# Modulation vectors computed beside the trunk: one merged side stage, four accumulators, per-section readiness counts

A Trainium2 kernel in raw Bass, reviewed for correctness before it was run.

## The reference

~~~python
import math
import jax, jax.numpy as jnp
from jax import lax
import numpy as np
D_MODEL = 1024
BATCH = 1
SEQ = 512
DEPTH = 2
CTX_LEN = 256
GRID_W = 64
EPS = 1e-6
A_HEADS = 4
A_QK_DIM = 64
A_V_DIM = 2 * A_QK_DIM
A_WIDTH = A_HEADS * A_V_DIM
ROPE_FREQS = A_QK_DIM // 4
ROPE_BASE = 10000.0
Q_BLOCK = 128
B_WIDTH = D_MODEL - A_WIDTH
B_GROUPS = 4
B_GROUP_CH = B_WIDTH // B_GROUPS
B_CHUNK = 128
EV_IN = 3 * A_WIDTH + 2 * B_WIDTH
EV_SPLITS = [A_WIDTH, 2 * A_WIDTH, 3 * A_WIDTH, 3 * A_WIDTH + B_WIDTH]
CONV_WIDTH = 31
N_KEYS = 128
N_EXPERTS = N_KEYS * N_KEYS
PEER_HEADS = 8
PEER_KEY_DIM = 128
PEER_TOPK = 16
PEER_TOKEN_BLOCK = 128
N_EVEN = (DEPTH + 1) // 2
N_ODD = DEPTH // 2
kernel_name = "hybrid_diffattn_gmlp_conformer_peer_dit"
def rms_norm(x):
    xf = x.astype(jnp.float32)
    return (xf * lax.rsqrt(jnp.mean(xf * xf, axis=-1, keepdims=True) + EPS)).astype(x.dtype)
def layer_norm(x, g, b):
    xf = x.astype(jnp.float32)
    mu = jnp.mean(xf, axis=-1, keepdims=True)
    var = jnp.mean(jnp.square(xf - mu), axis=-1, keepdims=True)
    return ((xf - mu) * lax.rsqrt(var + EPS)).astype(x.dtype) * g + b
def modulate(h, shift, scale):
    return rms_norm(h) * (1.0 + scale) + shift
def axial_rope(n_tokens):
    rows = n_tokens // GRID_W
    r = jnp.repeat(jnp.arange(rows, dtype=jnp.float32), GRID_W)
    col = jnp.tile(jnp.arange(GRID_W, dtype=jnp.float32), rows)
    inv = ROPE_BASE ** (-jnp.arange(ROPE_FREQS, dtype=jnp.float32) / ROPE_FREQS)
    ang = jnp.stack([r[:, None] * inv, col[:, None] * inv], axis=1)
    return jnp.cos(ang), jnp.sin(ang)
def apply_rope(x, cos, sin):
    xr = x.reshape(x.shape[:-1] + (2, 2, ROPE_FREQS))
    x1, x2 = xr[..., 0, :], xr[..., 1, :]
    cs = cos[None, :, None, None].astype(x.dtype)
    sn = sin[None, :, None, None].astype(x.dtype)
    out = jnp.stack([x1 * cs - x2 * sn, x1 * sn + x2 * cs], axis=-2)
    return out.reshape(x.shape)
def diff_attend(q, k, v, lam):
    s = jnp.einsum('bqhcd,bkhcd->bhcqk', q, k).astype(jnp.float32) * (A_QK_DIM ** -0.5)
    p = jax.nn.softmax(s, axis=-1)
    w = (p[:, :, 0] - lam * p[:, :, 1]).astype(v.dtype)
    return jnp.einsum('bhqk,bkhe->bqhe', w, v)
def spatial_gating(u, v, vn_g, vn_b, sgu_w, sgu_b):
    bsz, n, _ = v.shape
    v = layer_norm(v, vn_g, vn_b).reshape(bsz, n // B_CHUNK, B_CHUNK, B_GROUPS, B_GROUP_CH)
    mixed = jnp.einsum('gpq,bnqgc->bnpgc', sgu_w, v) + sgu_b.T[:, :, None]
    return u * mixed.reshape(bsz, n, B_WIDTH)
def even_mixer(h_lat, h_ctx, ctx_full, lam_init, w_in, w_out, q_gain, k_gain, lam_p, subln_g,
               vn_g, vn_b, sgu_w, sgu_b, cos, sin):
    bsz, n_lat, _ = h_lat.shape
    n_ctx = h_ctx.shape[1]
    lam_f = lam_p.astype(jnp.float32)
    lam = jnp.exp(jnp.sum(lam_f[0] * lam_f[1])) - jnp.exp(jnp.sum(lam_f[2] * lam_f[3])) + lam_init
    def heads(t, n):
        return t.reshape(bsz, n, A_HEADS, 2, A_QK_DIM)
    q, k, v, u, vg = jnp.split(h_lat @ w_in, EV_SPLITS, axis=-1)
    q = apply_rope(rms_norm(heads(q, n_lat)) * q_gain, cos, sin)
    k = apply_rope(rms_norm(heads(k, n_lat)) * k_gain, cos, sin)
    v = v.reshape(bsz, n_lat, A_HEADS, A_V_DIM)
    if ctx_full:
        qc, kc, vc, uc, vgc = jnp.split(h_ctx @ w_in, EV_SPLITS, axis=-1)
    else:
        kc, vc = jnp.split(h_ctx @ w_in[:, A_WIDTH:3 * A_WIDTH], 2, axis=-1)
    kc = rms_norm(heads(kc, n_ctx)) * k_gain
    vc = vc.reshape(bsz, n_ctx, A_HEADS, A_V_DIM)
    k_all = jnp.concatenate([kc, k], axis=1)
    v_all = jnp.concatenate([vc, v], axis=1)
    qb = q.reshape(bsz, n_lat // Q_BLOCK, Q_BLOCK, A_HEADS, 2, A_QK_DIM).swapaxes(0, 1)
    o = lax.map(lambda qi: diff_attend(qi, k_all, v_all, lam), qb)
    o = o.swapaxes(0, 1).reshape(bsz, n_lat, A_HEADS, A_V_DIM)
    def finish(o_att, u_, vg_, n):
        a = (rms_norm(o_att) * subln_g * (1.0 - lam_init)).reshape(bsz, n, A_WIDTH)
        g = spatial_gating(u_, vg_, vn_g, vn_b, sgu_w, sgu_b)
        return jnp.concatenate([a, g], axis=-1) @ w_out
    y_lat = finish(o, u, vg, n_lat)
    y_ctx = None
    if ctx_full:
        qc = rms_norm(heads(qc, n_ctx)) * q_gain
        y_ctx = finish(diff_attend(qc, kc, vc, lam), uc, vgc, n_ctx)
    return y_lat, y_ctx
def conformer_conv(h, pw1_w, pw1_b, dw_w, dw_b, ln_g, ln_b, pw2_w, pw2_b):
    a, g = jnp.split(h @ pw1_w + pw1_b, 2, axis=-1)
    z = a * jax.nn.sigmoid(g)
    pad = CONV_WIDTH // 2
    z = lax.conv_general_dilated(z, dw_w[:, None, :], window_strides=(1,), padding=[(pad, pad)],
                                 dimension_numbers=('NWC', 'WIO', 'NWC'),
                                 feature_group_count=D_MODEL) + dw_b
    z = jax.nn.silu(layer_norm(z, ln_g, ln_b))
    return z @ pw2_w + pw2_b
def peer_ffn(h, wq, keys, w_down, w_up):
    shape = h.shape
    hb = h.reshape(-1, PEER_TOKEN_BLOCK, D_MODEL)
    def block(xb):
        n = xb.shape[0]
        q = (xb @ wq).reshape(n, PEER_HEADS, 2, PEER_KEY_DIM)
        s = jnp.einsum('nhpd,hpkd->nhpk', q, keys).astype(jnp.float32)
        v1, i1 = lax.top_k(s[:, :, 0], PEER_TOPK)
        v2, i2 = lax.top_k(s[:, :, 1], PEER_TOPK)
        cand = (v1[..., :, None] + v2[..., None, :]).reshape(n, PEER_HEADS, PEER_TOPK * PEER_TOPK)
        cidx = (i1[..., :, None] * N_KEYS + i2[..., None, :]).reshape(n, PEER_HEADS, PEER_TOPK * PEER_TOPK)
        top_s, pos = lax.top_k(cand, PEER_TOPK)
        idx = jnp.take_along_axis(cidx, pos, axis=-1)
        g = jax.nn.softmax(top_s, axis=-1).astype(xb.dtype)
        act = jax.nn.gelu(jnp.einsum('nhkd,nd->nhk', w_down[idx], xb), approximate=False)
        return jnp.einsum('nhk,nhkd->nd', g * act, w_up[idx])
    return lax.map(block, hb).reshape(shape)
def setup_inputs(seed: int = 0) -> dict:
    key = jax.random.key(seed)
    ks = iter(jax.random.split(key, 32))
    def nrm(shape, scale):
        return jax.random.normal(next(ks), shape, jnp.float32) * scale
    D = D_MODEL
    return {
        'x': nrm((BATCH, SEQ, D), 1.0),
        'c': nrm((BATCH, D), 1.0),
        'ctx': nrm((BATCH, CTX_LEN, D), 1.0),
        'c_ctx': nrm((D,), 1.0),
        'ada_w': nrm((DEPTH, D, 6 * D), D ** -0.5),
        'ada_b': nrm((DEPTH, 6 * D), 0.02),
        'ev_w_in': nrm((N_EVEN, D, EV_IN), D ** -0.5),
        'ev_w_out': nrm((N_EVEN, A_WIDTH + B_WIDTH, D), (A_WIDTH + B_WIDTH) ** -0.5),
        'ev_q_gain': 1.0 + nrm((N_EVEN, A_QK_DIM), 0.05),
        'ev_k_gain': 1.0 + nrm((N_EVEN, A_QK_DIM), 0.05),
        'ev_lam': nrm((N_EVEN, 4, A_QK_DIM), 0.1),
        'ev_subln_g': 1.0 + nrm((N_EVEN, A_V_DIM), 0.05),
        'ev_vnorm_g': 1.0 + nrm((N_EVEN, B_WIDTH), 0.05),
        'ev_vnorm_b': nrm((N_EVEN, B_WIDTH), 0.02),
        'ev_sgu_w': nrm((N_EVEN, B_GROUPS, B_CHUNK, B_CHUNK), B_CHUNK ** -0.5),
        'ev_sgu_b': 1.0 + nrm((N_EVEN, B_GROUPS, B_CHUNK), 0.05),
        'od_pw1_w': nrm((N_ODD, D, 2 * D), D ** -0.5),
        'od_pw1_b': nrm((N_ODD, 2 * D), 0.02),
        'od_dw_w': nrm((N_ODD, CONV_WIDTH, D), CONV_WIDTH ** -0.5),
        'od_dw_b': nrm((N_ODD, D), 0.02),
        'od_ln_g': 1.0 + nrm((N_ODD, D), 0.05),
        'od_ln_b': nrm((N_ODD, D), 0.02),
        'od_pw2_w': nrm((N_ODD, D, D), D ** -0.5),
        'od_pw2_b': nrm((N_ODD, D), 0.02),
        'peer_wq': nrm((DEPTH, D, PEER_HEADS * 2 * PEER_KEY_DIM), D ** -0.5),
        'peer_keys': nrm((DEPTH, PEER_HEADS, 2, N_KEYS, PEER_KEY_DIM), PEER_KEY_DIM ** -0.5),
        'peer_down': nrm((DEPTH, N_EXPERTS, D), D ** -0.5),
        'peer_up': nrm((DEPTH, N_EXPERTS, D), PEER_HEADS ** -0.5),
    }
def reference(x, c, ctx, c_ctx, ada_w, ada_b, ev_w_in, ev_w_out, ev_q_gain, ev_k_gain, ev_lam,
              ev_subln_g, ev_vnorm_g, ev_vnorm_b, ev_sgu_w, ev_sgu_b, od_pw1_w, od_pw1_b, od_dw_w,
              od_dw_b, od_ln_g, od_ln_b, od_pw2_w, od_pw2_b, peer_wq, peer_keys, peer_down, peer_up):
    cos, sin = axial_rope(x.shape[1])
    last_read = 2 * (N_EVEN - 1)
    silu_c = jax.nn.silu(c)
    silu_cc = jax.nn.silu(c_ctx)
    for l in range(DEPTH):
        sh1, sc1, g1, sh2, sc2, g2 = jnp.split((silu_c @ ada_w[l] + ada_b[l])[:, None, :], 6, axis=-1)
        ctx_live = l < last_read
        if ctx_live:
            csh1, csc1, cg1, csh2, csc2, cg2 = jnp.split(silu_cc @ ada_w[l] + ada_b[l], 6, axis=-1)
        elif l == last_read:
            csh1, csc1 = jnp.split(silu_cc @ ada_w[l, :, :2 * D_MODEL] + ada_b[l, :2 * D_MODEL], 2, axis=-1)
        h = modulate(x, sh1, sc1)
        if l % 2 == 0:
            e = l // 2
            lam_init = 0.8 - 0.6 * math.exp(-0.3 * l)
            y, y_c = even_mixer(h, modulate(ctx, csh1, csc1), ctx_live, lam_init, ev_w_in[e], ev_w_out[e],
                                ev_q_gain[e], ev_k_gain[e], ev_lam[e], ev_subln_g[e], ev_vnorm_g[e],
                                ev_vnorm_b[e], ev_sgu_w[e], ev_sgu_b[e], cos, sin)
        else:
            o = l // 2
            conv_p = (od_pw1_w[o], od_pw1_b[o], od_dw_w[o], od_dw_b[o], od_ln_g[o], od_ln_b[o],
                      od_pw2_w[o], od_pw2_b[o])
            y = conformer_conv(h, *conv_p)
            y_c = conformer_conv(modulate(ctx, csh1, csc1), *conv_p) if ctx_live else None
        x = x + g1 * y
        x = x + g2 * peer_ffn(modulate(x, sh2, sc2), peer_wq[l], peer_keys[l], peer_down[l], peer_up[l])
        if ctx_live:
            ctx = ctx + cg1 * y_c
            ctx = ctx + cg2 * peer_ffn(modulate(ctx, csh2, csc2), peer_wq[l], peer_keys[l],
                                       peer_down[l], peer_up[l])
    return x
_drawn_inputs = setup_inputs
def setup_inputs(seed=0):
    import zlib
    import numpy as np
    out = dict(_drawn_inputs(seed))
    spreads = {}
    factors = {'ev_q_gain': 4.748,
     'ev_k_gain': 4.454,
     'ev_vnorm_b': 3.445,
     'od_pw1_b': 6.762,
     'od_dw_b': 4.88,
     'od_ln_g': 3.077,
     'od_ln_b': 6.589,
     'od_pw2_b': 4.6}
    for name, (base, spread) in spreads.items():
        noise = np.random.default_rng([zlib.crc32(name.encode()), seed]).standard_normal(out[name].shape)
        drawn = base * np.exp(spread * noise) if base else spread * noise
        out[name] = __import__('jax').numpy.asarray(drawn.astype(out[name].dtype))
    for name, factor in factors.items():
        out[name] = (out[name] * factor).astype(out[name].dtype)
    return out
~~~

## The kernel before

This version passed the check below.

Parts that the change does not touch are left out, as marked.

~~~python
from contextlib import ExitStack
import numpy as np
import concourse.bass as bass
from concourse import mybir
F32 = mybir.dt.float32
U32 = mybir.dt.uint32
ALU = mybir.AluOpType
ACT = mybir.ActivationFunctionType
AX = mybir.AxisListType
P = 128
D = 1024
KD = D // P
SEQ = 512
CTX = 256
NB = SEQ // P
NT = (SEQ + CTX) // P
LAYERS = 2
EPS = 1e-6
COLS = 512
HEADS = 4
QK = 64
VD = 128
KEYS = SEQ + CTX
LAM_INIT = 0.8 - 0.6
SCALE = QK ** -0.5
GROUPS = 4
TAPS = 31
PAD = TAPS // 2
N_KEYS = 128
PH = 8
TOPK = 16
SLOTS_PER_BLOCK = PH * TOPK
N_EXPERTS = N_KEYS * N_KEYS
LOW = -3.0e38
RING = 8
GROUP = 2
NG = RING // GROUP
ITERS = SLOTS_PER_BLOCK // RING
ADA_CH = [0, 12]
Q_CH, K_CH, V_CH, U_CH, VG_CH = 24, 25, 26, 27, 28
OUT_CH = 29
PW1_CH = 31
PW2_CH = 35
WQ_CH = [37, 41]
KEY_CH = 45
N_CHUNKS = 46
SH1, SC1, G1, SH2, SC2, G2 = range(6)
class Tile:
    def __init__(self, bank, frees_before, full_after):
        self.bank, self.frees_before, self.full_after = bank, frees_before, full_after
class Chunk:
    def __init__(self, source, buf, landed, cols):
        self.source, self.buf, self.landed, self.cols, self.last_use = source, buf, landed, cols, None
class Stage:
    def __init__(self, kind, layer=None, b=None, name=None, tiles=None, which=None, src=None, dest=None, out_t=None,
                 mods=None, parts=None, first=None, last=None, cost=(0,)):
        self.kind, self.layer, self.b, self.name, self.tiles, self.which = kind, layer, b, name, tiles, which
        self.src, self.dest, self.out_t, self.mods, self.parts = src, dest, out_t, mods, parts
        self.first, self.last = first, last
        self.cost = cost
class Plan:
    DUOS = 3
    BUFS = 2
    EARLY = 2
    def __init__(self):
        self.uses = [0] * (self.DUOS + 1)
        self.fulls = [0] * (self.DUOS + 1)
        self.n = 0
        self.chunks = []
        self.early_chunks = []
        self.landed = [0] * (self.BUFS + self.EARLY)
        self.counts = {}
        self.order = []
    def tile(self, parts=1, early=False):
        d = self.DUOS if early else self.n % self.DUOS
        self.n += not early
        t = Tile(d, self.uses[d], [self.fulls[d] + i + 1 for i in range(parts)])
        self.uses[d] += 1
        self.fulls[d] += parts
        return t
    def chunk(self, source, cols=(0, KD * COLS), early=False):
        line = self.early_chunks if early else self.chunks
        b = self.BUFS + len(line) % self.EARLY if early else len(line) % self.BUFS
        self.landed[b] += 16
        c = Chunk(source, b, self.landed[b], cols)
        line.append(c)
        return c
    def used(self, chunk, tile, part):
        chunk.last_use = (tile.bank, tile.full_after[part])
    def take(self, name, k=1):
        before = self.counts.get(name, 0)
        self.counts[name] = before + k
        return before
    def so_far(self, name):
        return self.counts.get(name, 0)
    def ada(self, layer, sections):
        s = Stage("ada", layer=layer, parts=[], cost=(7, 7, 2) * len(sections))
        for sec in sections:
            chunks = [self.chunk(ADA_CH[layer] + 2 * sec + j, early=sec == SH1) for j in range(2)]
            line = self.tile(2, early=True)
            for j in range(2):
                self.used(chunks[j], line, j)
            s.parts.append((sec, chunks, line, self.tile(early=True), self.take("mod_ready")))
        return s
    def side_ada(self, sections):
        s = Stage("side_ada", parts=[], cost=(1,) * (4 * len(sections) + 3))
        for layer, sec in sections:
            chunks = [self.chunk(ADA_CH[layer] + 2 * sec + j, early=True) for j in range(2)]
            for c in chunks:
                self.take("acc_ready")
                c.last_use = ("acc_ready", self.so_far("acc_ready"))
            s.parts.append((layer, sec, chunks, self.tile(2, early=True), sec in (G1, G2) and layer == 0))
            self.take("row_ready" if s.parts[-1][-1] else "mod_ready")
        return s
    def gate_row(self, layer, sec):
        s = Stage("gate_row", layer=layer, which=sec, cost=(2,))
        s.tile = self.tile()
        s.mods = self.so_far("mod_ready")
        self.take("row_ready")
        return s
    def front_norms(self):
        s = Stage("front_norms", cost=(2, 12))
        s.std = self.take("std_ready")
        s.h = self.take("h_ready", NT)
        s.tile = [self.tile() for _ in range(NT)]
        self.take("ht_ready", NT)
        return s
    def norm(self, src, dest, out_t, mods):
        s = Stage("norm", src=src, dest=dest, out_t=out_t, mods=mods, cost=(2, 4, 3) if dest else (2, 4))
        s.x_updates = self.so_far("x_updated")
        s.topk_before = self.so_far("topk_ready")
        s.mod = self.so_far("mod_ready")
        s.std = self.take("std_ready")
        s.h = self.take("h_ready")
        s.ht = self.take("ht_ready")
        s.tile = self.tile()
        if dest:
            s.back = self.tile()
            s.h2 = self.take("h2_ready")
        return s
    def heads(self, name, tiles, source, beside=None):
        s = Stage("heads", name=name, tiles=tiles, cost=(3.6, 4) * len(tiles) + (2,))
        s.ht = self.so_far("ht_ready")
        s.chunk = self.chunk(source)
        s.proj, s.turn = [None] * len(tiles), [None] * len(tiles)
        for n in range(len(tiles) + 1):
            if n < len(tiles):
                s.proj[n] = self.tile()
            if n:
                s.turn[n - 1] = self.tile()
            if n < len(tiles) and beside:
                beside.proj[n] = self.tile()
        self.used(s.chunk, s.proj[-1], 0)
        s.copied = self.take("qk_copied", len(tiles))
        s.summed = self.take("qk_summed", len(tiles))
        s.std = self.take("std_ready", len(tiles))
        s.turned = self.take("qk_rotated", len(tiles))
        s.done = self.take("qkt_ready", len(tiles))
        return s
    def keys_and_values(self, tiles):
# ... lines 161 to 167 left out
    def gating(self, b):
# ... lines 169 to 171 left out
        s.ut, s.vt, s.mt = self.tile(), self.tile(), self.tile()
# ... lines 173 to 179 left out
    def attend(self, b):
# ... lines 181 to 183 left out
        s.score[0] = [self.tile(2), self.tile(2)]
        for h in range(HEADS):
            if h + 1 < HEADS:
                s.score[h + 1] = [self.tile(2), self.tile(2)]
            s.turn[h], s.out[h] = self.tile(), self.tile()
# ... lines 189 to 197 left out
    def project(self, b, which):
        s = Stage("project", b=b, which=which, cost=(3, 3.6, 3.6, 3.6, 4) if which == "even" else (5, 3.6, 3.6, 4))
        s.rows = self.so_far("row_ready")
        if which == "even":
            s.cat = self.so_far("cat_ready")
            s.turn = self.tile()
# ... lines 204 to 206 left out
        s.tile = self.tile(2)
# ... lines 208 to 211 left out
    def conv_in(self, b):
# ... lines 213 to 215 left out
        s.out = [self.tile() for _ in range(4)]
# ... lines 217 to 221 left out
    def conv(self, b):
        s = Stage("conv", b=b, cost=(5.4,) * len(TAP_RUNS) + (5, 4))
        s.there, s.back = self.tile(), self.tile()
# ... lines 225 to 230 left out
    def select(self, layer, b):
# ... lines 232 to 234 left out
        for half in range(2):
# ... lines 236 to 238 left out
            s.q.append(self.tile(2))
            for j in range(2):
                self.used(wq[j], s.q[half], j)
            s.s.append(self.tile(2))
# ... lines 243 to 262 left out
    def beside(self, layer, b, makers, begun=()):
# ... lines 264 to 270 left out
        for i in range(groups):
            self.order.append((self.gather(layer, b, i, i + 1), 0))
            while at < len(phases) and spent + weight[at] / 2 < total * (i + 1) / (groups - AHEAD):
                spent += weight[at]
                self.order.append(phases[at])
                at += 1
        assert at == len(phases)
        self.run(self.finish(layer, b))
    def later(self):
        order, held, beside = [], [], False
        for s, phase in self.order:
            if s.kind == "gather" and s.last - s.first > 1:
                order += held + [(s, phase)]
                held = []
            elif s.kind == "gather":
                order += [(s, phase)] + held
                held, beside = [], True
            elif beside:
                held.append((s, phase))
            else:
                order.append((s, phase))
        return order + held
AHEAD = 6
SELECT_COST = (5, 5, 5, 4, 4, 4, 3)
ROOM = {"norm": (0, 0, 0), "gating": (1.5, 1.5, 1, 0, 0), "attend": (0,) * 10, "project": (0.5, 1.5, 1.5, 1, 0),
        "select": (1.5, 1.5, 1.5, 1.5) + (0,) * 15}
WITH_KV = 4
TAP_RUNS = [(lo, lo + 2) for lo in range(1, TAPS, 2)]
def phases_of(makers):
    stages = [make() for make in makers]
    phases = [(s, n) for s in stages for n in range(len(s.cost))]
    for late, n, after, m in (("heads", 2, "gating", 1), ("gating", 4, "attend", 0)):
        moved = [item for item in phases if (item[0].kind, item[1]) == (late, n)]
        if moved:
            phases.remove(moved[0])
            at = [(s.kind, k) for s, k in phases].index((after, m))
            phases.insert(at + 1, moved[0])
    return phases
def spread(p, phases, side):
    room = [ROOM[s.kind][n] if s.kind in ROOM else 1 for s, n in phases]
    done, so_far = 0, 0.0
    for item, r in zip(phases, room):
        p.order.append(item)
        so_far += r
        while done < len(side) and done < round(len(side) * so_far / sum(room), 6):
            p.order.append(side[done])
            done += 1
def make_plan():
    p = Plan()
    def ffn_prep(layer, b):
        return [lambda: p.norm(("x", b), ("h2", b % 2), ("one", 0), (layer, SH2)), lambda: p.select(layer, b)]
    def even(b):
        return [lambda: p.norm(("x", b), None, ("one", 0), (0, SH1)), lambda: p.heads("q", [b + CTX // P], Q_CH),
                lambda: p.gating(b), lambda: p.attend(b), lambda: p.project(b, "even")] + ffn_prep(0, b)
    def pointwise(b):
        return [lambda: p.norm(("x", b), None, ("pair", 0), (1, SH1)), lambda: p.norm(("x", b + 1), None, ("pair", 1), (1, SH1)),
                lambda: p.conv_in(b)]
    def odd(b):
        return [lambda: p.conv(b), lambda: p.project(b, "odd")] + ffn_prep(1, b)
    first, norms = p.ada(0, [SH1, SC1]), p.front_norms()
    p.order += [(first, 0), (first, 1), (first, 2), (norms, 0), (first, 3), (first, 4), (first, 5), (norms, 1)]
    p.run(Stage("lam"))
    k, v = p.keys_and_values(list(range(NT)))
    rest = p.side_ada([(0, G1), (0, G2), (0, SH2), (0, SC2)])
    kv = [item for n in range(NT) for item in ((k, 2 * n), (k, 2 * n + 1), (v, 2 * n), (v, 2 * n + 1))] + [(k, 2 * NT)]
    first_block = phases_of(even(0))
    later_mods = p.side_ada([(1, SH1), (1, SC1), (1, G1), (1, SH2), (1, SC2), (1, G2)])
    side = [(s, n) for s in (rest, later_mods) for n in range(len(s.cost))]
    with_kv = len(rest.cost) + WITH_KV
    spread(p, kv, side[:with_kv])
    spread(p, first_block[:-10], side[with_kv:])
    p.order += first_block[-10:-7]
    p.beside(0, 0, even(1), first_block[-7:])
    p.beside(0, 1, even(2))
    p.beside(0, 2, even(3) + pointwise(0))
    p.beside(0, 3, [lambda: p.gate_row(1, G1)] + odd(0))
    p.beside(1, 0, pointwise(2) + [lambda: p.gate_row(1, G2)] + odd(1))
    p.beside(1, 1, odd(2))
    p.beside(1, 2, odd(3))
    p.beside(1, 3, [])
    return p
def trunk_kernel(nc, A, out):
    plan = make_plan()
    with ExitStack() as ctx:
        def sb(name, shape, dt=F32):
            return ctx.enter_context(nc.sbuf_tensor(name, shape, dt))
        def sem(name):
            return ctx.enter_context(nc.semaphore(name))
        x = sb("x", [P, NB, D])
        mod = sb("mod", [P, LAYERS, 6, KD])
        ctx_mod = sb("ctx_mod", [P, 2, KD])
        ada_bias = sb("ada_bias", [P, LAYERS, 6, KD])
        g1_row = sb("g1_row", [P, D])
        g2_row = sb("g2_row", [P, D])
        ring = sb("ring", [P, RING, 2 * D])
        h2 = sb("h2", [P, 2, D])
        kept = sb("kept", [P, 6144])
        weights = sb("weights", [P, Plan.BUFS, KD, COLS])
        arena = sb("arena", [P, 8192])
        ident = sb("ident", [P, P])
# ... lines 371 to 404 left out
        acts = sb("acts", [P, RING])
        diag = sb("diag", [P, RING, P])
        psum = ctx.enter_context(nc.psum_tensor("psum", [P, 4, 2 * COLS], F32))
        ffn_out = psum[:, 3, :]
        store = ring[:].rearrange("p s n -> p (s n)")
        ht_all = store[:, 0:6144].rearrange("p (t k n) -> p t k n", t=NT, k=KD)
        ctx_x = store[:, 6144:8192].rearrange("p (t n) -> p t n", t=CTX // P)
        buffers = [weights[:, i] for i in range(Plan.BUFS)] + [
            store[:, 8192 + i * KD * COLS:8192 + (i + 1) * KD * COLS].rearrange("p (k n) -> p k n", k=KD) for i in range(Plan.EARLY)]
        k_t = kept[:, 0:3072].rearrange("p (h t) -> p h t", h=HEADS)
        v_all = kept[:, 3072:6144].rearrange("p (t n) -> p t n", t=NT)
        ZW = SEQ + 2 * PAD
        z_t = kept[:, 0:KD * ZW].rearrange("p (k t) -> p k t", k=KD)
        def at(start, n):
            return arena[:, start:start + n]
        h_tile = at(0, 1024)
        front_h = [at(t * D, D) for t in range(NT)]
        mod_line = h2[0:2, 1, :]
        mod_acc = [h2[:, 1, i * COLS:(i + 1) * COLS] for i in range(2)]
        h_t = at(1024, 1024).rearrange("p (k n) -> p k n", k=KD)
        q_t = at(2048, 512).rearrange("p (h n) -> p h n", h=HEADS)
        qk_raw, qk_sq, qk_rot = at(2560, 512), at(3072, 512), at(3584, 512)
        u_tile, vn_tile = at(4096, 512), at(4608, 512)
        o_tile, o_sq = at(5120, 512), at(3584, 512)
        cat = at(5632, 1024)
        probs = [[at(0, KEYS), at(1024, KEYS)], [at(4096, KEYS), at(6656, KEYS)]]
        lam_in = at(6144, 4 * QK).rearrange("p (a n) -> p a n", a=4)
        probs_t = at(2560, 768).rearrange("p (t n) -> p t n", t=NT)
        pq_t = at(2048, 2048).rearrange("p (g n) -> p g n", g=2 * PH)
        scores = at(4096, 2048).rearrange("p (g n) -> p g n", g=2 * PH)
        cand = at(6144, 2048).rearrange("p (h n) -> p h n", h=PH)
# ... lines 436 to 449 left out
        landed = [sem(f"chunk_landed{i}") for i in range(Plan.BUFS + Plan.EARLY)]
        full = [sem(f"psum_full{i}") for i in range(Plan.DUOS + 1)]
        free = [sem(f"psum_free{i}") for i in range(Plan.DUOS + 1)]
        act_step, dve_step = sem("act_step"), sem("dve_step")
        S = {n: sem(n) for n in (
# ... lines 455 to 468 left out
        N_PARAMS = 11
# ... lines 470 to 480 left out
        def _(sp):
# ... lines 482 to 484 left out
            def load_chunk(n):
                c = plan.chunks[n]
                if n >= Plan.BUFS:
                    sp.wait_ge(full[plan.chunks[n - Plan.BUFS].last_use[0]], plan.chunks[n - Plan.BUFS].last_use[1])
                lo, hi = c.cols
                sp.dma_start(buffers[c.buf].rearrange("p k n -> p (k n)")[:, 0:hi - lo],
# ... lines 491 to 516 left out
        def _(pool):
            for n, c in enumerate(plan.early_chunks):
                if n >= Plan.EARLY:
                    used = plan.early_chunks[n - Plan.EARLY].last_use
                    pool.wait_ge(S["acc_ready"] if used[0] == "acc_ready" else full[used[0]], used[1])
                pool.dma_start(buffers[c.buf].rearrange("p k n -> p (k n)"), A["chunks"][c.source]).then_inc(landed[c.buf], 16)
            pool.wait_ge(S["acc_ready"], plan.so_far("acc_ready"))
            table = A["experts"]
            def gathers(base, par, lo, hi):
# ... lines 526 to 545 left out
        def _(act):
# ... lines 547 to 551 left out
            def tile_ap(t, n):
                return psum[:, t.bank, 0:n]
            def await_tile(t, part=-1):
                act.wait_ge(full[t.bank], t.full_after[part])
            def evacuate(dst, t, src, name):
                await_tile(t)
# ... lines 558 to 561 left out
            act.activation(cond_silu[:], cond[:], ACT.Silu).then_inc(cond_act, 1)
            def signal(name, ins):
                ins.then_inc(S[name], 1)
            def ada(s):
                for sec, chunks, line, column, modded in s.parts:
                    yield
                    if modded:
                        act.wait_ge(S["mod_ready"], modded)
                    evacuate(mod_line, line, psum[0:2, line.bank, :], "line_ready")
                    yield
                    yield
            def side_ada(s):
                for _ in range(3):
                    yield
                for layer, sec, chunks, t, is_row in s.parts:
                    yield
                    yield
                    if is_row:
                        evacuate(g1_row[:] if sec == G1 else g2_row[:], t, tile_ap(t, D), "row_ready")
                    yield
                    yield
            def front_norms(s):
                act.wait_ge(x_landed, 32)
                act.wait_ge(consts, 3)
                for t in range(NT):
                    src = ctx_x[:, t, :] if t < CTX // P else x[:, t - CTX // P, :]
                    ins = act.activation(front_h[t], src, ACT.Square, accum_out=sumsq[:, t:t + 1])
                step(ins)
                signal("std_ready", act.activation(std[:, 0:NT], sumsq[:, 0:NT], ACT.Sqrt, bias=eps[:], scale=1.0 / D))
                yield
                act.wait_ge(S["mod_ready"], 2)
                for t in range(0, NT, 2):
                    await_tile(s.tile[t])
                    shift, scale = (ctx_mod[:, SH1], ctx_mod[:, SC1]) if t < CTX // P else (mod[:, 0, SH1], mod[:, 0, SC1])
                    for k in range(KD):
                        ins = act.activation(ht_all[:, t, k, :], tile_ap(s.tile[t], D)[:, k * P:(k + 1) * P], ACT.Identity,
                                             bias=shift[:, k:k + 1], scale=scale[:, k:k + 1])
                    step(ins)
                    act.sem_inc(free[s.tile[t].bank], 1)
# ... lines 601 to 613 left out
            def norm(s):
# ... lines 615 to 626 left out
                await_tile(s.tile)
                act.wait_ge(S["mod_ready"], s.mod)
                if s.out_t[0] == "all":
                    dst = ht_all[:, s.out_t[1]]
# ... lines 631 to 679 left out
            def attend(s):
                def exps(h):
                    for c in range(2):
                        t = s.score[h][c]
                        await_tile(t)
                        act.wait_ge(S["max_ready"], s.max + 2 * h + c + 1)
                        step(act.activation(probs[h % 2][c], tile_ap(t, KEYS), ACT.Exp,
                                            bias=neg_peak[:, h % 2, c:c + 1], scale=SCALE,
# ... lines 688 to 773 left out
        def _(dve):
# ... lines 775 to 790 left out
            dve.memset(zero_row[:], 0.0).then_inc(consts, 1)
            dve.memset(ones[:], 1.0).then_inc(consts, 1)
            dve.wait_ge(first_params, 32)
            def front_norms(s):
# ... lines 795 to 800 left out
                for t in range(1, NT, 2):
                    tile = s.tile[t]
                    dve.wait_ge(full[tile.bank], tile.full_after[0])
                    shift, scale = (ctx_mod[:, SH1], ctx_mod[:, SC1]) if t < CTX // P else (mod[:, 0, SH1], mod[:, 0, SC1])
                    for k in range(KD):
# ... lines 806 to 822 left out
            def ada(s):
                for sec, chunks, line, column, modded in s.parts:
                    yield
                    yield
                    dve.wait_ge(full[column.bank], column.full_after[-1])
                    both = tile_ap(column, 2 * KD).rearrange("p (k c) -> p c k", c=2)
                    for dst, c in ((ctx_mod[:, sec, :], 1), (mod[:, s.layer, sec, :], 0)):
                        issue(dve.scalar_tensor_tensor(out=dst, in0=both[:, c, :], scalar=1.0 if sec == SC1 else 0.0,
                                                       in1=ada_bias[:, s.layer, sec, :], op0=ALU.add, op1=ALU.add))
                    settle()
                    dve.sem_inc(free[column.bank], 1)
                    dve.sem_inc(S["mod_ready"], 1)
                    yield
            def side_ada(s):
                def columns(layer, sec, t):
                    dve.wait_ge(full[t.bank], t.full_after[-1])
                    step(dve.scalar_tensor_tensor(out=mod[:, layer, sec, :], in0=tile_ap(t, 2 * KD)[:, 0:2 * KD:2],
                                                  scalar=1.0 if sec in (SC1, SC2) else 0.0, in1=ada_bias[:, layer, sec, :],
                                                  op0=ALU.add, op1=ALU.add))
                    dve.sem_inc(free[t.bank], 1)
                    dve.sem_inc(S["mod_ready"], 1)
                before = None
                for layer, sec, chunks, t, is_row in s.parts:
                    for j in range(2):
                        c = chunks[j]
                        dve.wait_ge(landed[c.buf], c.landed)
                        if before:
                            dve.wait_ge(full[before[2].bank], before[2].full_after[j])
                        for k in range(KD):
                            weight, scale = buffers[c.buf][:, k, :], cond_silu[:, 0, k:k + 1]
                            if k == 0:
                                ins = dve.tensor_scalar(mod_acc[j], weight, scale, None, ALU.mult)
                            else:
                                ins = dve.scalar_tensor_tensor(out=mod_acc[j], in0=weight, scalar=scale, in1=mod_acc[j],
                                                               op0=ALU.mult, op1=ALU.add)
                            step(ins)
                            if k == KD // 2 - 1:
                                yield
                                if j and before and not before[3]:
                                    columns(*before[:3])
                        dve.sem_inc(S["acc_ready"], 1)
                        yield
                    before = (layer, sec, t, is_row)
                yield
                yield
                if not before[3]:
                    columns(*before[:3])
                yield
            def norm(s):
                dve.wait_ge(S["std_ready"], s.std + 1)
                src = ctx_x[:, s.src[1], :] if s.src[0] == "ctx" else x[:, s.src[1], :]
                step(dve.reciprocal(rstd[:, 0:1], std[:, 0:1]))
                signal("h_ready", dve.tensor_scalar(h_tile, src, rstd[:, 0:1], None, ALU.mult))
                yield
            def heads(s):
                for n, tok in enumerate(s.tiles):
                    yield
                    dve.wait_ge(S["qk_copied"], s.copied + n + 1)
                    v8 = qk_raw.rearrange("p (g n) -> p g n", n=QK)
# ... lines 882 to 887 left out
                    if n:
                        t = s.turn[n - 1]
                        dve.wait_ge(full[t.bank], t.full_after[0])
                    if tok < CTX // P:
                        signal("qk_rotated", dve.tensor_tensor(rot, v8, gain, ALU.mult))
# ... lines 893 to 907 left out
            def gating(s):
                for _ in range(3):
                    yield
                t = s.vt
                dve.wait_ge(full[t.bank], t.full_after[0])
                step(dve.bn_stats(stats[:, 0, :], tile_ap(t, 512)))
                signal("var_ready", dve.bn_aggr(meanvar[:], stats[:, 0, :]))
# ... lines 915 to 922 left out
                t = s.mt
                dve.wait_ge(full[t.bank], t.full_after[0])
                for g in range(GROUPS):
                    cols = slice(g * P, (g + 1) * P)
# ... lines 927 to 932 left out
            def attend(s):
                def peaks(h):
                    for c in range(2):
                        t = s.score[h][c]
                        dve.wait_ge(full[t.bank], t.full_after[1])
                        step(dve.tensor_reduce(peak[:, h % 2, c:c + 1], tile_ap(t, KEYS), AX.X, ALU.max))
                        signal("max_ready", dve.tensor_scalar(neg_peak[:, h % 2, c:c + 1], peak[:, h % 2, c:c + 1], -SCALE, None, ALU.mult))
# ... lines 940 to 968 left out
            def project(s):
                for _ in range(len(s.cost) - 1):
                    yield
                t = s.tile
                dve.wait_ge(full[t.bank], t.full_after[-1])
                dve.wait_ge(S["row_ready"], s.rows)
                step(dve.tensor_tensor(h_tile, tile_ap(t, 1024), g1_row[:], ALU.mult))
# ... lines 976 to 978 left out
            def conv_in(s):
# ... lines 980 to 982 left out
                for j in range(4):
                    for _ in range(3):
                        yield
                    if j % 2:
                        t = s.out[j]
                        dve.wait_ge(full[t.bank], t.full_after[0])
                        dve.wait_ge(S["sig_ready"], s.sig + j // 2 + 1)
                        for g in range(4):
# ... lines 991 to 998 left out
            def conv(s):
# ... lines 1000 to 1014 left out
                t = s.there
                dve.wait_ge(full[t.bank], t.full_after[0])
                issue(dve.bn_stats(stats[:, 0, :], tile_ap(t, 1024)[:, 0:512]))
                step(dve.bn_stats(stats[:, 1, :], tile_ap(t, 1024)[:, 512:1024]))
# ... lines 1019 to 1040 left out
            def select(s):
# ... lines 1042 to 1047 left out
                def shares(half):
# ... lines 1049 to 1057 left out
                    settle()
                def numbers(half, side):
                    slots, hot = slice(64 * half, 64 * half + 64), onehot
                    step(dve.tensor_tensor(hot, part_f[:, side, slots, None].to_broadcast([P, 64, TOPK]),
# ... lines 1062 to 1142 left out
        def _(pe):
# ... lines 1144 to 1146 left out
            def turn(t, src, n):
                claim(t)
                for k in range(n):
                    ins = pe.transpose(psum[:, t.bank, k * P:(k + 1) * P], src[:, k * P:(k + 1) * P], ident[:])
                ins.then_inc(full[t.bank], 1)
            def rows(dst, column, start, stop):
                for k in range(KD):
                    ins = pe.matmul(dst[:, k * P:(k + 1) * P], column(k).to_broadcast([P, P]), ident[:], start=start and k % 4 == 0,
                                    stop=stop, skip_group_check=True)
                return ins
            def linear(t, part, left, c, begin=True):
                pe.wait_ge(landed[c.buf], c.landed)
                if part == 0 and begin:
                    claim(t)
                dst = psum[:, t.bank, part * COLS:(part + 1) * COLS]
                for k in range(KD):
                    if k == KD // 2:
                        yield
                    ins = pe.matmul(dst, left[:, k, :], buffers[c.buf][:, k, :], start=k == 0 and begin, stop=k == KD - 1,
                                    skip_group_check=not begin)
                ins.then_inc(full[t.bank], 1)
            def linear_t(t, part, right, c):
                pe.wait_ge(landed[c.buf], c.landed)
                if part == 0:
                    claim(t)
                for g in range(COLS // P):
                    if g == 2:
                        yield
                    dst = psum[:, t.bank, part * COLS + g * P:part * COLS + (g + 1) * P]
                    for k in range(KD):
                        ins = pe.matmul(dst, buffers[c.buf][:, k, g * P:(g + 1) * P], right[:, k, :], start=k == 0, stop=k == KD - 1)
                ins.then_inc(full[t.bank], 1)
            def ada(s):
                pe.wait_ge(cond_act, 1)
                for sec, chunks, line, column, modded in s.parts:
                    for j in range(2):
                        c = chunks[j]
# ... lines 1184 to 1186 left out
                        for k in range(KD):
                            ins = pe.matmul(psum[0:2, line.bank, j * COLS:(j + 1) * COLS], cond_silu[:, :, k], buffers[c.buf][:, k, :],
                                            start=k == 0, stop=k == KD - 1)
                        ins.then_inc(full[line.bank], 1)
                        yield
                    pe.wait_ge(S["line_ready"], modded + 1)
                    claim(column)
                    for k in range(KD):
                        ins = pe.matmul(psum[:, column.bank, 2 * k:2 * k + 2], mod_line[:, k * P:(k + 1) * P], ident[0:2, 0:2],
                                        start=True, stop=True)
                    ins.then_inc(full[column.bank], 1)
                    yield
            def side_ada(s):
                for _ in range(3):
                    yield
                n = s.parts[0][2][0].last_use[1]
                for layer, sec, chunks, t, is_row in s.parts:
                    for j in range(2):
                        pe.wait_ge(S["acc_ready"], n)
                        n += 1
                        if j == 0:
                            claim(t)
                            if is_row:
                                rows(tile_of(t), lambda k: ada_bias[:, layer, sec, k:k + 1], True, False)
                        if is_row:
                            ins = pe.matmul(psum[:, t.bank, j * COLS:(j + 1) * COLS], ones[:], mod_acc[j], start=False, stop=True,
                                            skip_group_check=True)
                        else:
                            for g in range(COLS // P):
                                col = 2 * (j * (COLS // P) + g)
                                ins = pe.matmul(psum[:, t.bank, col:col + 2], mod_acc[j][:, g * P:(g + 1) * P], ones[:, 0:2],
                                                start=True, stop=True)
                        ins.then_inc(full[t.bank], 1)
                        yield
                        yield
            def front_norms(s):
                yield
                for t in range(NT):
                    pe.wait_ge(S["h_ready"], s.h + t + 1)
                    turn(s.tile[t], front_h[t], KD)
                yield
            def lam(s):
                pe.wait_ge(params, 16 * N_PARAMS)
                yield
            def gate_row(s):
                pe.wait_ge(S["mod_ready"], s.mods)
                claim(s.tile)
                rows(tile_of(s.tile), lambda k: mod[:, s.layer, s.which, k:k + 1], True, True).then_inc(full[s.tile.bank], 1)
                yield
            def tile_of(t):
                return psum[:, t.bank, :]
            def norm(s):
                yield
# ... lines 1240 to 1262 left out
            def gating(s):
# ... lines 1264 to 1269 left out
                for g in range(GROUPS):
                    ins = pe.matmul(psum[:, s.mt.bank, g * P:(g + 1) * P], sgu_t[:, g, :], vn_tile[:, g * P:(g + 1) * P],
                                    start=True, stop=True)
                ins.then_inc(full[s.mt.bank], 1)
                yield
            def attend(s):
                pe.wait_ge(S["qkt_ready"], s.qkt)
                pe.wait_ge(S["v_ready"], s.v)
                def score(h):
                    for c in range(2):
# ... lines 1280 to 1282 left out
                        for lo, hi in ((0, COLS), (COLS, KEYS)):
                            pe.matmul(psum[:, t.bank, lo:hi], q_t[r, h, :], k_t[r, h, lo:hi], start=True, stop=True).then_inc(
                                full[t.bank], 1)
                score(0)
                yield
                for h in range(HEADS):
# ... lines 1289 to 1296 left out
                    for kt in range(NT):
                        ins = pe.matmul(psum[:, t.bank, 0:VD], probs_t[:, kt, :], v_all[:, kt, h * VD:(h + 1) * VD],
                                        start=kt == 0, stop=kt == NT - 1)
                    ins.then_inc(full[t.bank], 1)
                    yield
            def project(s):
# ... lines 1303 to 1316 left out
            def conv_in(s):
                pe.wait_ge(S["ht_ready"], s.ht)
                for j in range(4):
# ... lines 1320 to 1322 left out
                    for g in range(COLS // P):
# ... lines 1324 to 1326 left out
                        if g == COLS // P - 1:
                            ins.then_inc(full[t.bank], 1)
                        yield
            def conv(s):
# ... lines 1331 to 1338 left out
            def select(s):
                pe.wait_ge(S["ht_ready"], s.ht)
                for half in range(2):
# ... lines 1342 to 1350 left out
                    for g in range(8):
                        ins = pe.matmul(psum[:, t.bank, g * P:(g + 1) * P], pq_t[:, 8 * half + g, :], keys[:, g * P:(g + 1) * P],
                                        start=True, stop=True)
                        if g % 4 == 3:
                            ins.then_inc(full[t.bank], 1)
                    yield
            def gather(s):
# ... lines 1358 to 1386 left out
def layouts(np_, i):
# ... lines 1388 to 1400 left out
    def blocks(a):
        return a.reshape(NB, P, -1).transpose(1, 0, 2)
    def columns(a):
        return a.reshape(-1, KD, P).transpose(2, 0, 1)
    return {
# ... lines 1406 to 1408 left out
        "iota16": np_.tile(np_.arange(TOPK, dtype=f), (P, 1)),
# ... lines 1410 to 1420 left out
def kernel(**inputs):
# ... lines 1422 to 1426 left out
    for name, a in laid.items():
        a = np.ascontiguousarray(a)
        arrays[f"in_{name}"] = a
        aps[name] = nc.dram_tensor(f"in_{name}", a.shape, mybir.dt.from_np(a.dtype), kind="ExternalInput").ap()
    out = nc.dram_tensor("out_x", (SEQ, D), F32, kind="ExternalOutput").ap()
# ... lines 1432 to 1435 left out
~~~

## The change

The two side stages that build the modulation sections on the vector engine become one ten-section stage. Its accumulators grow from two to four by borrowing `diag`, which the expert phase does not need yet. The tensor engine then runs four phases behind the vector engine, and a section's columns are read two sections later, so neither engine stalls on the other. Norms and gate rows wait for the count of the sections they read, kept in `mod_counts`, rather than for every section planned so far.

~~~diff
--- before.py
+++ after.py
@@ -70,8 +70,9 @@
         self.early_chunks = []
         self.landed = [0] * (self.BUFS + self.EARLY)
         self.counts = {}
         self.order = []
+        self.mod_counts = {}
     def tile(self, parts=1, early=False):
         d = self.DUOS if early else self.n % self.DUOS
         self.n += not early
         t = Tile(d, self.uses[d], [self.fulls[d] + i + 1 for i in range(parts)])
@@ -100,23 +101,25 @@
             line = self.tile(2, early=True)
             for j in range(2):
                 self.used(chunks[j], line, j)
             s.parts.append((sec, chunks, line, self.tile(early=True), self.take("mod_ready")))
+            self.mod_counts[layer, sec] = self.so_far("mod_ready")
         return s
     def side_ada(self, sections):
-        s = Stage("side_ada", parts=[], cost=(1,) * (4 * len(sections) + 3))
+        s = Stage("side_ada", parts=[], cost=(1,) * (4 * len(sections) + 5))
         for layer, sec in sections:
             chunks = [self.chunk(ADA_CH[layer] + 2 * sec + j, early=True) for j in range(2)]
             for c in chunks:
                 self.take("acc_ready")
                 c.last_use = ("acc_ready", self.so_far("acc_ready"))
             s.parts.append((layer, sec, chunks, self.tile(2, early=True), sec in (G1, G2) and layer == 0))
             self.take("row_ready" if s.parts[-1][-1] else "mod_ready")
+            self.mod_counts[layer, sec] = self.so_far("mod_ready")
         return s
     def gate_row(self, layer, sec):
         s = Stage("gate_row", layer=layer, which=sec, cost=(2,))
         s.tile = self.tile()
-        s.mods = self.so_far("mod_ready")
+        s.mods = self.mod_counts[layer, sec]
         self.take("row_ready")
         return s
     def front_norms(self):
         s = Stage("front_norms", cost=(2, 12))
@@ -128,9 +131,9 @@
     def norm(self, src, dest, out_t, mods):
         s = Stage("norm", src=src, dest=dest, out_t=out_t, mods=mods, cost=(2, 4, 3) if dest else (2, 4))
         s.x_updates = self.so_far("x_updated")
         s.topk_before = self.so_far("topk_ready")
-        s.mod = self.so_far("mod_ready")
+        s.mod = max(self.mod_counts[mods], self.mod_counts[mods[0], mods[1] + 1])
         s.std = self.take("std_ready")
         s.h = self.take("h_ready")
         s.ht = self.take("ht_ready")
         s.tile = self.tile()
@@ -293,9 +296,9 @@
 AHEAD = 6
 SELECT_COST = (5, 5, 5, 4, 4, 4, 3)
 ROOM = {"norm": (0, 0, 0), "gating": (1.5, 1.5, 1, 0, 0), "attend": (0,) * 10, "project": (0.5, 1.5, 1.5, 1, 0),
         "select": (1.5, 1.5, 1.5, 1.5) + (0,) * 15}
-WITH_KV = 4
+WITH_KV = 21
 TAP_RUNS = [(lo, lo + 2) for lo in range(1, TAPS, 2)]
 def phases_of(makers):
     stages = [make() for make in makers]
     phases = [(s, n) for s in stages for n in range(len(s.cost))]
@@ -330,16 +333,14 @@
     first, norms = p.ada(0, [SH1, SC1]), p.front_norms()
     p.order += [(first, 0), (first, 1), (first, 2), (norms, 0), (first, 3), (first, 4), (first, 5), (norms, 1)]
     p.run(Stage("lam"))
     k, v = p.keys_and_values(list(range(NT)))
-    rest = p.side_ada([(0, G1), (0, G2), (0, SH2), (0, SC2)])
+    rest = p.side_ada([(0, G1), (0, G2), (0, SH2), (0, SC2), (1, SH1), (1, SC1), (1, G1), (1, SH2), (1, SC2), (1, G2)])
     kv = [item for n in range(NT) for item in ((k, 2 * n), (k, 2 * n + 1), (v, 2 * n), (v, 2 * n + 1))] + [(k, 2 * NT)]
     first_block = phases_of(even(0))
-    later_mods = p.side_ada([(1, SH1), (1, SC1), (1, G1), (1, SH2), (1, SC2), (1, G2)])
-    side = [(s, n) for s in (rest, later_mods) for n in range(len(s.cost))]
-    with_kv = len(rest.cost) + WITH_KV
-    spread(p, kv, side[:with_kv])
-    spread(p, first_block[:-10], side[with_kv:])
+    side = [(rest, n) for n in range(len(rest.cost))]
+    spread(p, kv, side[:WITH_KV])
+    spread(p, first_block[:-10], side[WITH_KV:])
     p.order += first_block[-10:-7]
     p.beside(0, 0, even(1), first_block[-7:])
     p.beside(0, 1, even(2))
     p.beside(0, 2, even(3) + pointwise(0))
@@ -419,9 +420,10 @@
             return arena[:, start:start + n]
         h_tile = at(0, 1024)
         front_h = [at(t * D, D) for t in range(NT)]
         mod_line = h2[0:2, 1, :]
-        mod_acc = [h2[:, 1, i * COLS:(i + 1) * COLS] for i in range(2)]
+        diag_rows = diag[:].rearrange("p s n -> p (s n)")
+        mod_acc = [h2[:, 1, 0:COLS], h2[:, 1, COLS:D], diag_rows[:, 0:COLS], diag_rows[:, COLS:D]]
         h_t = at(1024, 1024).rearrange("p (k n) -> p k n", k=KD)
         q_t = at(2048, 512).rearrange("p (h n) -> p h n", h=HEADS)
         qk_raw, qk_sq, qk_rot = at(2560, 512), at(3072, 512), at(3584, 512)
         u_tile, vn_tile = at(4096, 512), at(4608, 512)
@@ -570,9 +572,9 @@
                     evacuate(mod_line, line, psum[0:2, line.bank, :], "line_ready")
                     yield
                     yield
             def side_ada(s):
-                for _ in range(3):
+                for _ in range(5):
                     yield
                 for layer, sec, chunks, t, is_row in s.parts:
                     yield
                     yield
@@ -833,41 +835,42 @@
                     dve.sem_inc(free[column.bank], 1)
                     dve.sem_inc(S["mod_ready"], 1)
                     yield
             def side_ada(s):
-                def columns(layer, sec, t):
+                def columns(layer, sec, chunks, t, is_row):
+                    if is_row:
+                        return
                     dve.wait_ge(full[t.bank], t.full_after[-1])
                     step(dve.scalar_tensor_tensor(out=mod[:, layer, sec, :], in0=tile_ap(t, 2 * KD)[:, 0:2 * KD:2],
                                                   scalar=1.0 if sec in (SC1, SC2) else 0.0, in1=ada_bias[:, layer, sec, :],
                                                   op0=ALU.add, op1=ALU.add))
                     dve.sem_inc(free[t.bank], 1)
                     dve.sem_inc(S["mod_ready"], 1)
-                before = None
-                for layer, sec, chunks, t, is_row in s.parts:
+                for p, (layer, sec, chunks, t, is_row) in enumerate(s.parts):
+                    if p >= 2:
+                        columns(*s.parts[p - 2])
                     for j in range(2):
-                        c = chunks[j]
+                        c, acc_j = chunks[j], mod_acc[2 * (p % 2) + j]
                         dve.wait_ge(landed[c.buf], c.landed)
-                        if before:
-                            dve.wait_ge(full[before[2].bank], before[2].full_after[j])
+                        if p >= 2:
+                            before = s.parts[p - 2][3]
+                            dve.wait_ge(full[before.bank], before.full_after[j])
                         for k in range(KD):
                             weight, scale = buffers[c.buf][:, k, :], cond_silu[:, 0, k:k + 1]
                             if k == 0:
-                                ins = dve.tensor_scalar(mod_acc[j], weight, scale, None, ALU.mult)
+                                ins = dve.tensor_scalar(acc_j, weight, scale, None, ALU.mult)
                             else:
-                                ins = dve.scalar_tensor_tensor(out=mod_acc[j], in0=weight, scalar=scale, in1=mod_acc[j],
+                                ins = dve.scalar_tensor_tensor(out=acc_j, in0=weight, scalar=scale, in1=acc_j,
                                                                op0=ALU.mult, op1=ALU.add)
                             step(ins)
                             if k == KD // 2 - 1:
                                 yield
-                                if j and before and not before[3]:
-                                    columns(*before[:3])
                         dve.sem_inc(S["acc_ready"], 1)
                         yield
-                    before = (layer, sec, t, is_row)
-                yield
-                yield
-                if not before[3]:
-                    columns(*before[:3])
+                columns(*s.parts[-2])
+                for _ in range(4):
+                    yield
+                columns(*s.parts[-1])
                 yield
             def norm(s):
                 dve.wait_ge(S["std_ready"], s.std + 1)
                 src = ctx_x[:, s.src[1], :] if s.src[0] == "ctx" else x[:, s.src[1], :]
@@ -1196,26 +1199,27 @@
                                         start=True, stop=True)
                     ins.then_inc(full[column.bank], 1)
                     yield
             def side_ada(s):
-                for _ in range(3):
+                for _ in range(5):
                     yield
                 n = s.parts[0][2][0].last_use[1]
-                for layer, sec, chunks, t, is_row in s.parts:
+                for p, (layer, sec, chunks, t, is_row) in enumerate(s.parts):
                     for j in range(2):
+                        acc_j = mod_acc[2 * (p % 2) + j]
                         pe.wait_ge(S["acc_ready"], n)
                         n += 1
                         if j == 0:
                             claim(t)
                             if is_row:
                                 rows(tile_of(t), lambda k: ada_bias[:, layer, sec, k:k + 1], True, False)
                         if is_row:
-                            ins = pe.matmul(psum[:, t.bank, j * COLS:(j + 1) * COLS], ones[:], mod_acc[j], start=False, stop=True,
+                            ins = pe.matmul(psum[:, t.bank, j * COLS:(j + 1) * COLS], ones[:], acc_j, start=False, stop=True,
                                             skip_group_check=True)
                         else:
                             for g in range(COLS // P):
                                 col = 2 * (j * (COLS // P) + g)
-                                ins = pe.matmul(psum[:, t.bank, col:col + 2], mod_acc[j][:, g * P:(g + 1) * P], ones[:, 0:2],
+                                ins = pe.matmul(psum[:, t.bank, col:col + 2], acc_j[:, g * P:(g + 1) * P], ones[:, 0:2],
                                                 start=True, stop=True)
                         ins.then_inc(full[t.bank], 1)
                         yield
                         yield
~~~

## The check

The check is the build for the chip, then a run in the instruction-level simulator with its race detector on. The run must end, and the outputs must be finite and agree with the reference within bounds. The ways it can end:

A. it passes
B. a data race: two accesses to the same memory (SBUF, PSUM or DRAM) that nothing orders, a PSUM bank conflict among them
C. a semaphore race: a wait that different increments can meet, or an increment or clear that is not ordered with a wait and can change what the wait sees
D. deadlock or hang: instructions wait on each other for ever, whether the build finds the cycle, the simulator stops, or the run times out
E. NaN or inf turns up in an output or on the way
F. wrong values: finite, but they differ from the reference by more than the check allows
G. a read of memory that was never written or still holds another tile's data, or an access out of bounds
H. the build refuses the kernel: no space, an operand or instruction that the hardware rules do not allow, or a check of the builder such as low-precision accumulation
I. the chip stops the program with an error

## The review, before the run

**Phase counts.** The plan gives `4 * len(sections) + 5`, which is 45 for ten sections.
- ScalarE and PE yield 5 + 4·10 times.
- VectorE yields 4·10, then 4, then 1.
- All three make 45, so no generator drifts against `plan.order`.

**Deadlock.** The calls, numbered from 0, are:
- VectorE finishes accumulator (p, j) in call 4p+2j+1. PE consumes it in call 4p+2j+5.
- VectorE runs `columns(*s.parts[p - 2])` in call 4p. It needs PE's second half of part p−2, issued in call 4p−1.
- Reuse of the accumulator in calls 4p and 4p+2 needs PE calls 4p−3 and 4p−1.
- PE claims part p's tile in call 4p+5. A column part p−1 is freed by VectorE in call 4p+4, and a row part by ScalarE in call 4p+3.
- At the tail, part 8 is read in call 40, after PE call 39. Part 9 is read in call 44, after PE call 43. PE's claim for part 9 in call 41 follows the free in call 40.

Every dependency points to an earlier call, or to another engine's same call without a cycle (ScalarE call 4p+7 on PE call 4p+7).

**Consumers of the sections.** `mod_ready` reaches 1 and 2 in `ada`. The side stage then gives SH2=3, SC2=4 for layer 0 and SH1=5, SC1=6, G1=7, SH2=8, SC2=9, G2=10 for layer 1. VectorE alone increments it, in part order.
- `norm` takes the larger of its shift and scale counts: 2, 4, 6 or 9. `gate_row` takes 7 or 10. Each covers exactly what is read.
- `WITH_KV = 21` puts calls 0 to 20 inside the key/value phases. Call 20 publishes layer 0's SC2, so the first block's second norm has it.
- Both gate rows are evacuated in ScalarE calls 7 and 11, before `project` needs `row_ready` 2.
- All `mod_counts` keys exist before any norm or gate row is planned.

**Accumulator reuse.** Part p writes `mod_acc[2 * (p % 2) + j]` after `dve.wait_ge(full[before.bank], before.full_after[j])` on part p−2, the last reader of those bytes. PE indexes the same way and waits on `acc_ready` n, starting at 1. `diag` is 8·128 = 1024 fp32 per partition, so two 512-column halves fit exactly.

**`h2[:, 1]` and `diag` against other users.** `mod_line` was last read by PE before the column tile that VectorE awaited in `ada`. Block 1's norm writes `h2[:, 1]` later, from a PE tile issued after the side stage. The gather phase needs the top-k from VectorE, which comes in program order after call 44. That call waited for PE's last read of `diag`. `spread` emits all remaining side items by `select` phase 3, the last phase with room.

**PSUM duo 3.** Side tiles are claimed one at a time against `free`, so PE never writes while VectorE or ScalarE reads. `ffn_out` uses the duo only after the side stage, and the last `columns` read sits at the same point in the order as before.

**Early chunk buffers.** The pool queue waits for the last use of the chunk two back before refilling: `acc_ready` for a side chunk, `full` for the two of `ada`. It waits for the full count of 20 before gathers overwrite the ring.

**Lost ordering from smaller waits.** Later norms no longer wait for all ten sections. Their reads touch only the counted sections. Hazards on `h_t` and `h2` go through PE tiles, not through `mod_ready`.

**Shapes and numerics.** Operand shapes, the product order and the `start` flags are unchanged. Each accumulator starts with a `tensor_scalar` write, so no stale bytes are read. No SBUF is added.

**Least trusted.** This is the borrowing of `diag`, since its gather code and any setup use are not shown. Everything that runs beside gathers must already keep off it, which leaves only setup, and no shown setup line touches it.

Chances: A 88%, B 5%, C 1%, D 2%, E 0.5%, F 2%, G 0.5%, H 0.7%, I 0.3%.

Forecast: A.

## The result

The version passed the check.

## Which parts matter

Each of these was run through the same check:

- the change without its part at lines 1200 to 1217 (from `for _ in range(3):`) of the kernel before: failed with a data race ("RaceCondition: Single-core race (core 0) / WRITE(h2) without proper synchronization with prior op READ(h2) which is PE instruction #168, but this WRITE is only synchronized with PE instructions through #163. / Prior Instruction I-12176 :  PE Matmult wait:S[acc_ready]>=4 out=[dt.float32@psum_set+3584:[[4096, 128], [1, 512]]] in=[dt.float32@h2_set+1536:[[2048, 128], [1, 512]], dt.float32@ones_set:[[128, 128], [1, 128]]] start_tensor_calc=False stop_tensor_calc=True tile_size=(128, 128) tile_position=(0, 0)  update:S[psum_full3]++1")

## Why

**Accumulator reuse.** This is the place the run with a part left out decides. VectorE writes part p into `mod_acc[2 * (p % 2) + j]`, and the wait that guards this names part p−2: `before = s.parts[p - 2][3]`, then `dve.wait_ge(full[before.bank], before.full_after[j])`. That is enough only if part p−1 is read from the other pair. PE ensures it with `acc_j = mod_acc[2 * (p % 2) + j]`.

With PE's hunk left out, PE reads `mod_acc[j]` for every part. The reported read waits for `acc_ready` 4. The count `n` starts at 1 and rises twice per part, so 4 is part 1's second half. It reads `h2_set+1536`, which is `h2[:, 1]` from column 512, the old `mod_acc[1]`. The sums for that half lie in `diag`.

VectorE's next write to those `h2` bytes inside the stage is part 2's second half, whose reuse wait names part 0. No wait covers PE's late read, which fits the report of synchronisation "only" through an earlier PE instruction. The message does not name the writing instruction, so this pairing is an inference. The values would presumably also have been wrong, since part 1 would be built from another part's sums (not run).

**PE's distance behind VectorE.** The same hunk moves the lead from 3 to 5. Number the calls of each engine's generator from 0.
- PE claims part p's tile in call 4p+5.
- VectorE frees column part p−1 in call 4p+4, since `columns(*s.parts[p - 2])` now runs at the head of a part.

With a lead of 3, PE's claim would fall in call 4p+3, ahead of that release. It would then depend on whether anything VectorE does between those calls needs PE. The failed run stopped on the race, so it does not settle whether the lead of 5 is needed (not run).

**Per-section counts.** The merged stage is planned before `first_block`. The old `self.so_far("mod_ready")` would therefore give 10 in the first norm. In the planned order that norm comes after side calls 0 to 20, which publish only up to 4. The remaining calls follow in later phases.

ScalarE would wait for 10 in the norm. VectorE would reach the `heads` wait on `qk_copied` before side call 44, which publishes the tenth, and that wait needs ScalarE to move past the norm. By reading, this would hang (not run). `self.mod_counts[mods]` with its neighbour gives 2, 4, 6 or 9, and the gate rows give 7 or 10. One engine makes every increment, in part order, so each count means exactly those sections.

**The end of the stage.** `columns(*s.parts[-2])` in call 40 frees the tile that PE claims for part 9 in call 41. After four more yields, call 44 reads part 9, which PE finished in call 43. Reading part 9 at once in call 40 would make VectorE wait for a PE call three calls ahead (not run).

**Borrowing `diag` and `h2[:, 1]`.** Part 9 is odd, so it is the last in `diag`. Its `columns` waits for `t.full_after[-1]`, which comes after PE's last read. `spread` emits every side call before `first_block[-10:-7]`, and the gathers follow. `diag` has 8·128 = 1024 columns, exactly two halves of 512. The first norm with `SH2` writes `h2[:, 0]`, not the borrowed half.

The passing run shows that the detector found no race in any of this. It does not show which single wait is indispensable; the run with a part left out shows that the PE hunk, taken as a whole, is needed.

## On a chip

`dve.sem_inc(S["acc_ready"], 1)` stands apart from the last accumulate, and the Trainium skill's PSUM page says that an increment executed by the sequencer can fire before earlier engine work completes. On a chip the hand-over therefore rests on `step(ins)` having waited for completion first. The body of `step` is not printed. The race detector's pass is consistent with that, but no run on a chip is shown.

## The review in hindsight

The forecast was right. The deciding step is under accumulator reuse: VectorE waits "on part p−2, the last reader of those bytes", and "PE indexes the same way". The run without PE's hunk fits the need for both together: the bytes in its report are those of the two-buffer index, and the p−2 wait does not cover that read. That run also kept the lead of 3, so the index alone was not tested.

The call arithmetic (4p+5 for the claim, 4p+4 and 4p+3 for the releases, 40 to 44 at the tail) agrees with the code.

One step was thinner than the rest. "Hazards on `h_t` and `h2` go through PE tiles" was stated with no line quoted. The review checked that the smaller `mod_ready` counts cover what is read and that the lost ordering is harmless. It did not note that, by reading (not run), merging the stages makes them necessary: a wait for all sections in the first norm would ask for 10 when only 4 have been published by then.

## What to carry to other kernels

When a buffer set grows from two to four, check that producer and consumer use the same index and that the reuse wait names the last reader of those exact bytes. The run with the consumer's hunk left out, so with its old index and its old lead, failed with a data race. Take the numbers in the detector's message (semaphore value, element offset) and count back to the part and half before deciding whether a wait is missing or an index is wrong.
